# A change to a kernel

A Trainium2 kernel in raw Bass. Each change is traced through the code before it is run; then its result is given, and at the end why.

## The inputs

From the reference program:

~~~python
D_MODEL = 1024
BATCH = 1
SEQ = 1024
DEPTH = 1
DEC_BATCH = 8
DEC_SEQ = 1
PAST_LEN = 1024
PAGE_SIZE = 128
A_HEADS = 4
A_DK = 128
A_DV = 128
A_WIDTH = A_HEADS * A_DK
A_CHUNK = 64
B_WIDTH = 512
B_BLOCKS = 8
B_BW = B_WIDTH // B_BLOCKS
CONV_W = 4
LRU_C = 8.0
C_HEADS = 8
C_KV_HEADS = 2
C_GROUP = C_HEADS // C_KV_HEADS
C_DH = 64
C_WIDTH = C_HEADS * C_DH
CMP_LEN = 32
CMP_STRIDE = 16
SLC_BLK = 64
SLC_TOPN = 16
WINDOW = 512
Q_BLK = 128
SLC_QBLK = 32
ROPE_THETA = 10000.0
ATT_SCALE = C_DH ** -0.5
N_BRANCH = 3
BR_WIDTH = 512
C_KV_COLS = 6 * C_KV_HEADS * C_DH
IN_SIZES = (A_WIDTH, A_WIDTH, A_WIDTH, A_WIDTH, B_WIDTH, B_WIDTH, C_WIDTH, C_KV_COLS, 3 * C_HEADS, C_WIDTH, N_BRANCH * D_MODEL)
N_IN = sum(IN_SIZES)
ALPHA = (2 * DEPTH) ** 0.25
BETA = (8 * DEPTH) ** -0.25
LN_EPS = 1e-5
NEG_INF = -1e30
FORCED_SCORE = 1e9
kernel_name = 'hybrid_hgrn2_rglru_nsa_decoder_step'
~~~

The reference program's inputs, by name, type and shape:

~~~text
x_prompt: float32 [1, 1024, 1024]
x_sample: float32 [8, 1, 1024]
c_prompt: float32 [1, 1024]
c_sample: float32 [8, 1024]
cache_nsa_kv: float32 [1, 80, 128, 4, 2, 64]
page_table: int32 [8, 8]
state_win_kv: float32 [1, 8, 512, 2, 2, 64]
state_hgrn: float32 [1, 8, 4, 128, 128]
state_rglru: float32 [1, 8, 512]
state_conv: float32 [1, 8, 3, 512]
ada_w: float32 [1, 1024, 3072]
ada_b: float32 [1, 3072]
w_in: float32 [1, 1024, 7960]
a_lb: float32 [1, 512]
a_norm_g: float32 [1, 512]
b_conv_w: float32 [1, 4, 512]
b_conv_b: float32 [1, 512]
b_gate_a_w: float32 [1, 8, 64, 64]
b_gate_a_b: float32 [1, 512]
b_gate_x_w: float32 [1, 8, 64, 64]
b_gate_x_b: float32 [1, 512]
b_lambda: float32 [1, 512]
c_cmp_pos: float32 [1, 2, 32, 64]
c_cmp_w1: float32 [1, 2, 2048, 64]
c_cmp_w2: float32 [1, 2, 64, 64]
w_branch: float32 [1, 3, 512, 1024]
w_out: float32 [1, 1024, 1024]
ln_g: float32 [1, 1024]
ln_b: float32 [1, 1024]
~~~

## The kernel

This version passes the check below. Parts that the changes do not touch are left out, as marked.

~~~python
import concourse.bass as bass
from concourse import mybir
F32 = mybir.dt.float32
F32R = mybir.dt.float32r
BF16 = mybir.dt.bfloat16
I32 = mybir.dt.int32
ALU = mybir.AluOpType
ACT = mybir.ActivationFunctionType
AX = mybir.AxisListType.X
MUL, ADD, SUB, MAX, MIN = ALU.mult, ALU.add, ALU.subtract, ALU.max, ALU.min
P = 128
D = 1024
KT = D // P
NS = 8
T = 1024
NT = T // P
TC = NS + T
CH = TC // 3
W = 512
HD = 64
NCMP = 63
C0 = 4 * W + 2 * W
CKV = C0 + W
CCG = CKV + 768
CCZ = CCG + 24
CMG = CCZ + W
ALPHA = 2.0 ** 0.25
EPS = 1e-5
SCALE = HD ** -0.5
NEG = -1e30
LRU_C = 8.0
LEVELS = [64, 32, 16, 8, 4, 2, 1]
ND = 6
XR = 128 * 2
BASE = 16512
END = (229368 - BASE) // 4
O_H = 0
O_G = O_H + 2 * KT * TC
O_CS = O_G + 1272
O_RAW = O_CS + 2328
O_W = O_RAW + 3 * 1024
O_F = O_W + 8192
# ... lines 43 to 60 left out
    def rope(pos):
        ang = (pos.astype(np.float32)[:, None] * inv[None, :]).astype(np.float32)
        c, s = np.cos(ang), np.sin(ang)
        return np.concatenate([c, c, s, -s], 1).astype(np.float32)
# ... lines 65 to 82 left out
class Ring:
    def __init__(self, nc, ctx, name, slots):
        self.full = ctx.enter_context(nc.semaphore(name + "_full"))
        self.free = ctx.enter_context(nc.semaphore(name + "_free"))
        self.p, self.c = 0, 0
        self.p0, self.c0 = 0, 0
        self.pslots = self.cslots = slots
    def restart_filling(self, slots):
        self.p0, self.pslots = self.p, slots
    def restart_emptying(self, slots):
        self.c0, self.cslots = self.c, slots
    def acquire(self, eng):
        if self.p - self.p0 >= self.pslots:
            eng.wait_ge(self.free, self.p - self.pslots + 1)
        self.p += 1
        return (self.p - self.p0 - 1) % self.pslots
    def take(self, eng):
        self.c += 1
        eng.wait_ge(self.full, self.c)
        return (self.c - self.c0 - 1) % self.cslots
class Steps:
    def __init__(self, eng, own):
        self.eng, self.own, self.n = eng, own, {}
    def fire(self, ins, sem):
        ins.then_inc(sem, 1)
        self.n[sem.name] = self.n.get(sem.name, 0) + 1
        return self.n[sem.name]
    def mark(self, sem):
        self.eng.sem_inc(sem, 1)
        self.n[sem.name] = self.n.get(sem.name, 0) + 1
    def __call__(self, ins, sem=None):
        sem = sem or self.own
        self.eng.wait_ge(sem, self.fire(ins, sem))
# ... lines 116 to 131 left out
UNITS = w_units()
U_CZ, U_A, U_B, U_M, U_O = 6, 8, 16, 20, 44
def attention_units():
    u = []
    for t in range(NT):
        u.append((0, t, 0, 0, 0, 4))
        for k in (1, 2):
            for hh in range(4):
                for g in range(2):
                    n = t + 1 if k == 1 else min(t + 1, 5)
                    u.append((k, t, hh, g, t + 1 - n, n))
    return u
AU = attention_units()
def score_banks(u):
    return [u % 4] if AU[u][1] < 4 else [2 * (u % 2), 2 * (u % 2) + 1]
def scores_before(u):
    users = [w for w in range(max(0, u - 4), u) if set(score_banks(w)) & set(score_banks(u))]
    return users[-1] if users else None
def scores_due(u):
    def ahead(w):
        return min(w + 2, len(AU) - 1) if w + 2 < len(AU) and AU[w + 2][1] < 4 else min(w + 1, len(AU) - 1)
    first = ahead(u - 1) + 1 if u else 1
    return range(first, ahead(u) + 1)
def layer_program(nc, ctx, a, o):
    def sb(name, off, shape, dt=F32, parts=P):
        n = 1
        for x in shape:
            n *= x
        size = n * (2 if dt == BF16 else 4)
        assert 4 * off + size <= 4 * END, (name, off, size)
        t = nc.alloc_sbuf_tensor_at(name, [parts] + list(shape), dt, offset=BASE + 4 * off)
        return t[tuple([slice(None)] * (len(shape) + 1))]
    def sem(name):
        return ctx.enter_context(nc.semaphore(name))
    ps = ctx.enter_context(nc.psum_tensor("ps", [P, 8, 512], F32))
    H = [sb("h_hi", O_H, [KT, TC], F32R), sb("h_lo", O_H + KT * TC, [KT, TC], F32R)]
    Hf = [x.bitcast(F32) for x in H]
    G = sb("const_g", O_G, [GN])
    ID = G[:, 0:128]
    o_ = O_G + GN
    MOD = sb("mod", o_, [24, 9]); o_ += 216
    PRM = sb("prm", o_, [60]); o_ += 64
    CST = sb("cst", o_, [4, 32]); o_ += 128
    G3 = sb("g3", o_, [NT, 24]); o_ += 192
    SM = sb("sm", o_, [2, 24]); o_ += 48
    NM = sb("nm", o_, [8]); o_ += 8
    CW = sb("cw", o_, [24]); o_ += 24
    PB = sb("posbias", o_, [2]); o_ += 8
    C8 = sb("c8", o_, [8]); o_ += 8
    LN = sb("ln", o_, [32]); o_ += 32
    KP = sb("pages", o_, [64], I32); o_ += 64
    POST = sb("post", o_, [64]); o_ += 64
    assert o_ <= O_CS, o_
    CS = sb("cs", O_CS, [1816], parts=NS)
    CSR = sb("csr", O_CS + 1816, [512], parts=NS)
    RAW = sb("w_raw", O_RAW, [3, 4, 256])
    WS = [[sb("w%d_%s" % (i, x), O_W + 4096 * i + 2048 * j, [8, 256], F32R) for j, x in enumerate(("hi", "lo"))]
          for i in range(2)]
    WX = [[sb("w%d_%s" % (i, x), O_F + 12384 + 4096 * (i - 2) + 2048 * j, [8, 256], F32R)
           for j, x in enumerate(("hi", "lo"))] for i in (2, 3)]
    def wslot(u):
        if u < U_O:
            return WS[u % 2]
        return (WS + WX)[u - U_O]
    XIN = sb("xin", O_F, [NT, D])
    ADW = sb("adw", O_F + 8192, [4, 8, 256])
    ADG = sb("adg", O_F, [4, 8, 256])
    HRAW = sb("hraw", O_F + 16384, [2, T])
    o_ = O_F + 18432
    XS = sb("xs", o_, [D], parts=NS)
    C9 = sb("c9", o_ + 1024, [D], parts=9)
    PRMR = sb("prmr", o_ + 2048, [P], parts=60)
    CSTR = sb("cstr", o_ + 2176, [W], parts=32)
    CT = sb("ct", O_F + 20224 + 1536, [8, 9])
    HRS = sb("hrs", o_ + 2760, [8, 8])
    POSR = sb("posr", o_ + 2832, [2, HD], parts=64)
    KV = sb("kv", O_F, [NT, 768])
    KTT = sb("kt", O_F + 6144, [4, T])
    QRT = sb("qrt", O_F + 10240, [4, T])
    CC = sb("const_c", O_F + 14336, [1792])
    QT = sb("qt", O_F + 16128, [4, T])
    o_ = O_F + 20224
    QTOK = sb("qtok", o_, [512])
    QRTOK = sb("qrtok", o_ + 512, [512])
    RTA = sb("rta", o_ + 1024, [256])
    RTB = sb("rtb", o_ + 1280, [256])
    HKV = sb("hkv", o_, [2, P])
    KCB = sb("kcb", o_ + 256, [P])
    PBA = sb("pba", o_ + 960, [2, P])
    CGT = sb("cgt", O_F + 5 * 768, [TC], parts=24)
    VCB = sb("vcb", o_ + 384, [P])
    W2B = sb("w2b", o_ + 512, [2, P])
    W1B = sb("w1b", O_W, [2, 32, P])
    PR = sb("pr", O_W, [3, 1024])
    PT = sb("pt", O_W + 3072, [2, 1024])
    SC = sb("sc", O_W + 5120, [512])
    TO = sb("to", O_W + 5632, [2, 512])
    W1S = sb("w1s", O_W + 6144, [2, 16, HD])
    o_ = O_F
    PG = sb("pg", o_, [2, 8, 256]); o_ += 4096
    PGC = sb("pgc", o_, [2, 4, 512]); o_ += 4096
    WR = sb("wr", o_, [2, 4, 256]); o_ += 2048
    CMT = sb("cmt", o_, [2, 2, 512]); o_ += 2048
    KST = sb("kst", o_, [T]); o_ += 1024
    KWT = sb("kwt", o_, [512]); o_ += 512
    O_SRW = o_
    SRW = sb("srw", o_, [1040], parts=8); o_ += 1040
# ... lines 239 to 241 left out
    HKS = sb("hks", o_, [2, 2 * NCMP], parts=64); o_ += 256
    KCS = sb("kcs", o_, [64]); o_ += 64
    VCS = sb("vcs", o_, [P], parts=64); o_ += 128
    PCS = sb("pcs", o_, [72], parts=8); o_ += 72
    SEL = sb("sel", o_, [112], parts=8); o_ += 112
    QBD = sb("qbd", o_, [2, 64]); o_ += 128
    NKT = sb("nkt", o_, [8]); o_ += 8
    PTS = sb("pts", o_, [112]); o_ += 112
    OTS = sb("ots", o_, [3, 64]); o_ += 192
# ... lines 251 to 254 left out
    NVR = sb("nvr", o_, [2, P], parts=1); o_ += 256
    assert o_ <= O_F + 16128
    EXQ = sb("exq", O_SRW, [512], parts=64)
    QROW = sb("qrow", O_SRW + 512, [2, P], parts=64)
    YF = sb("yf", O_F, [4, TC])
    SGZ = sb("sgz", O_F + 4128, [2, 512])
    YTK = sb("ytk", O_F + 5152, [2, 512])
    o_ = O_F + 6176
    CGX = sb("cgx", o_, [24], parts=64)
    GX = sb("gx", o_ + 24, [3], parts=64)
    CZX = sb("czx", o_ + 32, [512], parts=64)
    CZ1 = sb("cz1", o_ + 544, [64], parts=64)
    CZ2 = sb("cz2", o_ + 608, [64], parts=64)
    OSB = sb("osb", o_ + 672, [3, 64], parts=64)
    YSM = sb("ysm", o_ + 864, [512], parts=64)
    o_ = O_F
    LM = sb("lm", o_, [8, P], BF16); o_ += 512
    RM = sb("rm", o_, [T], BF16); o_ += 512
    ONES = sb("ones", o_, [P]); o_ += 128
    AS = []
# ... lines 275 to 279 left out
    XQ = sb("xq", o_, [2, 9, XR]); o_ += 2 * 9 * XR
    DD = sb("dd", o_, [ND, XR]); o_ += ND * XR
    EL = sb("el", o_, [2, 2]); o_ += 8
    SGA = sb("sga", o_, [TC]); o_ += TC
    MSK = sb("msk", o_, [8, P]); o_ += 1024
    STA = sb("sta", o_, [P]); o_ += 128
    KOT = sb("kot", o_, [2, P]); o_ += 256
    YA = sb("ya", o_, [TC]); o_ += TC
    assert o_ <= END, o_ - END
    CA = sb("const_a", O_F + 1152 + 5280, [2176])
    STS = sb("sts", O_CS, [NS, P])
    OT = sb("ot", O_CS + 1024, [TC])
    ATT = sb("att", O_CS + 2056, [2, P])
    YH = [sb("y_hi", O_F, [4, TC], F32R), sb("y_lo", O_F + 4 * TC, [4, TC], F32R)]
    o_ = O_F + 8 * TC
    BXP = sb("bxp", o_, [2, 8 + 3 + T]); o_ += 2 * 1040
    BZ = sb("bz", o_, [2, TC]); o_ += 2 * TC
    BU = sb("bu", o_, [2, TC]); o_ += 2 * TC
    BR = sb("br", o_, [TC]); o_ += TC
    BI = sb("bi", o_, [TC]); o_ += TC
    BA = sb("ba", o_, [TC]); o_ += TC
    BT = sb("bt", o_, [TC]); o_ += TC
    BHS = sb("bhs", o_, [TC]); o_ += TC
    GWB = sb("gwb", o_, [2, 2, P]); o_ += 512
    OCO = sb("oco", o_, [2, 32]); o_ += 64
    OCR = sb("ocr", o_, [4, P], parts=32); o_ += 512
    assert o_ <= END, o_ - END
    ACC = sb("acc", O_F + 8 * TC, [8, TC])
    o_ = O_F + 16 * TC
    SGM = sb("sgm", O_CS, [2, TC])
    TMM = sb("tmm", o_, [CH]); o_ += CH
    YST = sb("yst", o_, [TC * 2]); o_ += 2 * TC
    assert o_ <= END, o_ - END
    GB = sb("gb", O_CS, [D])
    GSR = sb("gsr", O_CS + 1024, [D], parts=9)
    XRL = sb("xrl", O_F, [3, D])
    RR = sb("rr", O_F + 3072, [2, D])
    YY = sb("yy", O_F + 5120, [2, D])
    LNG = sb("lng", O_F + 7168, [D])
    LNB = sb("lnb", O_F + 8192, [D])
    BST = sb("bst", O_F + 9216, [2, 6])
    BAG = sb("bag", O_F + 9232, [4])
    scratch = [nc.dram_tensor("y_spill%d" % n, [P, 4, TC], F32, kind="Internal").ap() for n in range(2)]
    win = a["w_in"][0]
    const_g, const_c, const_a = a["const_g"], a["const_c"], a["const_a"]
    ld = {n: sem("ld_" + n) for n in ("g", "x", "cc", "w1", "lng", "sts", "yst")}
    adw_in = [sem("adw_in%d" % i) for i in range(4)]
    w1_first, w1_before = adw_in[3], 48
    raw_in = [sem("raw_in%d" % i) for i in range(3)]
    gw_in = [sem("gw_in%d" % i) for i in range(2)]
# ... lines 330 to 336 left out
    kv_out = []
    def ring(name, slots):
        return Ring(nc, ctx, name, slots)
    ev = {}
    def e(name):
        if name not in ev:
            ev[name] = sem(name)
        return ev[name]
    halves_before = [0]
    for u in UNITS:
        halves_before.append(halves_before[-1] + u[2])
    act3 = ring("xt", 6)
    hraw_ring = ring("hraw", 2)
    p1 = ring("p1", 4)
    tq = ring("tq", 2)
    tr = ring("tr", 2)
    ta = ring("ta", 1)
    tv = ring("tv", 1)
    sa = ring("sa", 2)
    sv = ring("sv", 1)
    pz = ring("pz", 4)
    tz = ring("tz", 2)
    pq = ring("pq", 2)
    pf = ring("pf", 2)
    y_sent = [sem("y_sent%d" % i) for i in range(2)]
    yp = o["y_prompt"][0].rearrange("(t p) d -> p t d", p=P)
    def y_out(sp, t):
        sp.wait_ge(e("y_ready"), t + 1)
        if t:
            sp.dma_start(yp[:, t - 1], YY[:, t % 2]).then_inc(y_sent[t % 2], 16)
        else:
            sp.dma_start(o["y_sample"].rearrange("b t d -> (b t) d"), YY[0:8, 0]).then_inc(y_sent[0], 16)
    def yc_transposes(pe, t):
        pe.wait_ge(e("yc_tok"), t)
        b = tz.acquire(pe)
        for i in range(4):
            last = nc.tensor.transpose(ps[:, 4 + b, P * i:P * i + P], YTK[:, (t - 1) % 2, P * i:P * i + P], ID)
        last.then_inc(tz.full, 1)
    def yc_out(act, st, t):
        q = tz.take(act)
        st(nc.scalar.activation(YF[:, :, NS + P * (t - 1):NS + P * t], ps[:, 4 + q, :].rearrange("p (c t) -> p c t", c=4), ACT.Copy), tz.free)
    def a_items(h):
        plan = "F P0 P1 R0 P2 R1 P3 P4 R2 P5 R3 P6 P7 R4 P8 S R5 P9 R6 P10 R7 N P11".split()
        return [(x[0], int(x[1:] or 0)) for x in plan if (x[0] == "P" and h < 4) or (x[0] != "P" and h > 0)]
    block = ctx.enter_context(nc.Block())
    @block.sync
    def _(sp):
        total = [0]
        def out_dma(dst, src):
            sp.dma_start(dst, src).then_inc(outs, 16)
            total[0] += 16
# ... lines 388 to 401 left out
        adv = a["ada_w"][0].rearrange("(k p) n -> p k n", p=P)
        xv = a["x_prompt"][0].rearrange("(t p) d -> p t d", p=P)
        for i in range(8):
            if i >= 4:
                sp.wait_ge(e("ada_used"), i - 3)
            sp.dma_start(ADW[:, i % 4], adv[:, :, 256 * i:256 * i + 256]).then_inc(adw_in[i % 4], 16)
            sp.dma_start(XIN[:, i], xv[:, i]).then_inc(ld["x"], 16)
        half = [0]
        def load_half(u, hf):
            name, runs, nh = UNITS[u]
            n = half[0]
            half[0] += 1
            if n >= 3:
                sp.wait_ge(half_split, n - 2)
            c = 0
            for col, w in runs:
                if name.startswith("br"):
                    src = a["w_branch"][0, int(name[2])].rearrange("(k p) n -> p k n", p=P)[:, :, col:col + w]
                elif name == "out":
                    src = a["w_out"][0].rearrange("(k p) n -> p k n", p=P)[:, 4 * hf:4 * hf + 4, col:col + w]
                else:
                    src = win.rearrange("(k p) n -> p k n", p=P)[:, 4 * hf:4 * hf + 4, col:col + w]
                sp.dma_start(RAW[:, n % 3, :, c:c + w], src).then_inc(raw_in[n % 3], 16)
                c += w
        def load_unit(u):
            for hf in range(UNITS[u][2]):
                load_half(u, hf)
        load_unit(0)
        load_unit(1)
        sp.wait_ge(act3.full, 16)
        for i in range(4):
            sp.dma_start(ADG[:, i], adv[:, :, 2 * D + 256 * i:2 * D + 256 * i + 256]).then_inc(adw_in[i], 16)
        sp.wait_ge(e("h_ready"), 1)
        sp.dma_start(CC, const_c).then_inc(ld["cc"], 16)
        for u in range(2, 6):
            load_unit(u)
        def load_w1(c, sem_):
            for h in range(2):
                hp = slice(64 * h, 64 * h + 64)
                sp.dma_start(W1B[hp, c, :, hp], a["c_cmp_w1"][0, c].rearrange("(j d) o -> d j o", d=HD)).then_inc(sem_, 16)
# ... lines 442 to 470 left out
            def page(j):
                i = sp.value_load(KP[0:1, 8 * b + j:8 * b + j + 1], min_val=0, max_val=npool - 1)
                return cache[bass.ds(i, 1)]
# ... lines 474 to 505 left out
        def head_out(h):
            sp.wait_ge(e("ya_done"), h + 1)
            sp.dma_start(scratch[1][:, h], YA).then_inc(spilled, 16)
            out_dma(o["hgrn_sample"][0, :, h].rearrange("b k v -> k b v"), STS)
            out_dma(o["hgrn_prompt"][0, 0, h], STA)
            sp.wait_ge(outs, total[0])
            sp.wait_ge(spilled, 16 * (h + 2))
            sp.sem_inc(e("a_free"), 1)
            if h < 3:
                sp.dma_start(STS, a["state_hgrn"][0, :, h + 1].rearrange("b k v -> k b v")).then_inc(ld["sts"], 16)
# ... lines 516 to 546 left out
        for m in range(3):
            def y_in(hf):
                n = 2 * (m - 1) + hf
                if n:
                    sp.wait_ge(e("yst_used"), n)
                else:
                    sp.wait_ge(outs, total[0])
                sp.dma_start(YST, scratch[2 - m][:, 2 * hf:2 * hf + 2].rearrange("p c t -> p (c t)")).then_inc(ld["yst"], 16)
            for i in range(8):
                if m and i == 0:
                    y_in(0)
                if m or i > 1:
                    load_unit(U_M + 8 * m + i)
                if m and i == 0:
                    y_in(1)
        load_unit(U_O)
        sp.wait_ge(e("acc_split"), 1)
        for t in (LNG, a["ln_g"]), (LNB, a["ln_b"]):
            sp.dma_start(t[0], t[1][0:1].to_broadcast([P, D])).then_inc(ld["lng"], 16)
        for u in range(U_O + 1, U_O + 4):
            load_unit(u)
        for t in range(9):
            if t >= 3:
                sp.wait_ge(e("x_used"), t - 2)
            if t:
                sp.dma_start(XRL[:, t % 3], xv[:, t - 1]).then_inc(adw_in[t % 3], 16)
            else:
                sp.dma_start(XRL[0:8, 0], a["x_sample"].rearrange("b t d -> (b t) d")).then_inc(adw_in[0], 16)
            if t >= 2:
                y_out(sp, t - 2)
# ... lines 577 to 582 left out
    def _(pool):
        st = Steps(pool, own["pool"])
        n = [0]
        arrived = [0, 0, 0]
        def split_unit(u):
            for hf in range(UNITS[u][2]):
                split_half(u, hf)
# ... lines 590 to 627 left out
        def differences(h, q):
            S = AS[h % 2]
# ... lines 630 to 669 left out
    def _(pe):
        mm = nc.tensor.matmul
        def split_product(out, wt, ht, ks, wcols, hcols, w_is_lhs):
            last = None
            n = len(ks)
            for i, k in enumerate(ks):
                for j, (x, y) in enumerate(((0, 0), (0, 1), (1, 0))):
                    wa, ha = wt[x][:, k, wcols], ht[y][:, k, hcols]
                    l, r = (wa, ha) if w_is_lhs else (ha, wa)
                    last = mm(out, lhsT=l, rhs=r, start=(i == 0 and j == 0), stop=(i == n - 1 and j == 2))
            return last
        def weights(u):
            pe.wait_ge(half_split, halves_before[u + 1])
        def drain(*rings):
            for r in rings:
                if r.p:
                    pe.wait_ge(r.free, r.p)
        pe.wait_ge(ld["g"], (2 + 1 + 7 + 2 + 2) * 16)
        nc.tensor.transpose(ps[:, 7, 0:60], PRMR, ID[0:60, 0:60])
        for j in range(4):
            nc.tensor.transpose(ps[:, 7, 64 + 32 * j:96 + 32 * j], CSTR[:, P * j:P * j + P], ID[0:32, 0:32])
        for k in range(8):
            last = nc.tensor.transpose(ps[:, 7, 192 + 9 * k:201 + 9 * k], C9[:, P * k:P * k + P], ID[0:9, 0:9])
        last = nc.tensor.transpose(ps[:, 7, 448:512], POSR.rearrange("p h d -> p (h d)"), ID[0:64, 0:64])
        last.then_inc(e("cols_psum"), 1)
        pe.wait_ge(e("ct_ready"), 1)
        def modulation(i):
            pe.wait_ge(adw_in[i % 4], 16 * (i // 4 + 1))
            for j in (2 * i, 2 * i + 1):
                for k in range(8):
                    last = mm(ps[:, 6, 9 * j:9 * j + 9], lhsT=ADW[:, i % 4, k, P * (j % 2):P * (j % 2) + P],
                              rhs=CT[:, k, :], start=(k == 0), stop=(k == 7))
            last.then_inc(e("ada_used"), 1)
        for i in range(8):
            modulation(i)
        pe.wait_ge(ld["x"], 9 * 16)
        for d in range(8):
            dc = slice(P * d, P * d + P)
            last = nc.tensor.transpose(ps[:, 7, 320 + 8 * d:328 + 8 * d], XS[:, dc], ID[0:8, 0:8])
        last.then_inc(e("cols_psum"), 1)
        for d in range(8):
            dc = slice(P * d, P * d + P)
            for hf in range(2):
                b = act3.acquire(pe)
                for t in range(4):
                    last = nc.tensor.transpose(ps[:, b, P * t:P * t + P], XIN[:, 4 * hf + t, dc], ID)
                last.then_inc(act3.full, 1)
        drain(act3)
        pe.wait_ge(e("h_ready"), 1)
        def tok_cols(t):
            return slice(0, P) if t == 0 else slice(NS + P * (t - 1), NS + P * t)
        def transpose_q(t):
            pe.wait_ge(e("q_tok"), t)
            b = tq.acquire(pe)
            for i in range(4):
                last = nc.tensor.transpose(ps[:, 4 + b, P * i:P * i + P], QTOK[:, P * i:P * i + P], ID)
            last.then_inc(tq.full, 1)
            pe.wait_ge(e("q_roped"), t)
            b = tr.acquire(pe)
            for i in range(4):
                last = nc.tensor.transpose(ps[:, 6 + b, P * i:P * i + P], QRTOK[:, P * i:P * i + P], ID)
            last.then_inc(tr.full, 1)
        weights(1)
        for t in range(9):
            b = p1.acquire(pe)
            for half in range(2):
                last = split_product(ps[:, b, 256 * half:256 * half + 256], wslot(half), H, range(8),
                                     slice(0, 256), tok_cols(t), False)
            last.then_inc(p1.full, 1)
            if t >= 2:
                transpose_q(t - 1)
        pe.wait_ge(p1.full, 9)
        pe.sem_inc(w_used, 2)
        transpose_q(8)
        def transpose_k(u, t):
            if u == 3:
                pe.wait_ge(e("kv_tok"), t)
                b = tq.acquire(pe)
                for i in range(2):
                    last = nc.tensor.transpose(ps[:, 4 + b, P * i:P * i + P], KV[:, t - 1, P * i:P * i + P], ID)
                last.then_inc(tq.full, 1)
            else:
                c = 256 if u == 4 else 512
                pe.wait_ge(e("k_roped"), 8 * (u - 4) + t)
                b = tr.acquire(pe)
                nc.tensor.transpose(ps[:, 6 + b, 0:P], KV[:, t - 1, c:c + P], ID).then_inc(tr.full, 1)
        b = p1.acquire(pe)
        for j in range(8):
            if j % 2 == 0:
                pe.wait_ge(adw_in[j // 2], 48)
            for k in range(8):
                last = mm(ps[:, b, 9 * j:9 * j + 9], lhsT=ADG[:, j // 2, k, P * (j % 2):P * (j % 2) + P],
                          rhs=CT[:, k, :], start=(k == 0), stop=(k == 7))
        last.then_inc(p1.full, 1)
        weights(2)
        for c in range(3):
            b = p1.acquire(pe)
            last = split_product(ps[:, b, 0:CH], wslot(2), H, range(8), slice(0, P), slice(CH * c, CH * c + CH), True)
            last.then_inc(p1.full, 1)
        pe.wait_ge(p1.full, p1.p)
        pe.sem_inc(w_used, 1)
        pe.wait_ge(p1.free, p1.p)
        b = p1.acquire(pe)
        for t in range(9):
            c0, n = (0, NS) if t == 0 else (NS + P * (t - 1), P)
            last = nc.tensor.transpose(ps[0:n, b, 24 * t:24 * t + 24], CGT[:, c0:c0 + n], ID[0:24, 0:24])
        last.then_inc(p1.full, 1)
        for u in range(3, 6):
            weights(u)
            for t in range(9):
                b = p1.acquire(pe)
                last = split_product(ps[:, b, 0:256], wslot(u), H, range(8), slice(0, 256), tok_cols(t), False)
                last.then_inc(p1.full, 1)
                if t >= 2:
                    transpose_k(u, t - 1)
            pe.wait_ge(p1.full, p1.p)
            pe.sem_inc(w_used, 1)
            transpose_k(u, 8)
# ... lines 788 to 828 left out
        def transposes(u):
            k, t, hh, g, k0, n = AU[u]
            pe.wait_ge(e("p_exp"), u + 1)
            for c in range(0, n, 4):
                rg = ta if c == 0 else tv
                rg.acquire(pe)
                bank = 4 if c == 0 else 5
                for i in range(min(4, n - c)):
                    last = nc.tensor.transpose(ps[:, bank, P * i:P * i + P], PR[:, u % 3, P * (c + i):P * (c + i) + P], ID)
                last.then_inc(rg.full, 1)
            need.append((ta.p, tv.p))
# ... lines 840 to 859 left out
        NU = len(AU)
# ... lines 861 to 872 left out
        for x in range(2):
            nc.tensor.transpose(ps[:, 2, 64 * x:64 * x + 64], QROW[:, x, :], ID[0:64, 0:64])
        nc.tensor.transpose(ps[:, 2, 128:136], CS[:, 768:896], ID[0:8, 0:8]).then_inc(e("q_cols"), 1)
        pe.wait_ge(e("q_bd"), 1)
        def page_transposes(b, groups):
# ... lines 878 to 890 left out
        def hidden(b):
            pe.wait_ge(sa.free, 4 * b + 2)
            pe.wait_ge(sv.free, 3 * b + 2)
            if b:
                pe.wait_ge(e("s_gelu"), b)
            for c in range(2):
                for j in range(16):
                    last = mm(ps[0:64, 3, 128 * c:128 * c + 2 * NCMP], lhsT=W1S[:, c, j, :],
                              rhs=CMT[:, c, :, j:j + 8 * (NCMP - 1) + 1:8], start=(j == 0), stop=(j == 15))
            last.then_inc(e("s_hid"), 1)
# ... lines 901 to 904 left out
        for b in range(NS):
# ... lines 906 to 938 left out
            for i in range(3):
                nc.tensor.transpose(ps[:, 7, 484 + 8 * i:492 + 8 * i], PW8[:, P * i:P * i + P], ID[0:8, 0:8])
            nc.tensor.transpose(ps[:, 6, 0:8], PW8[:, 384:512], ID[0:8, 0:8]).then_inc(e("s_pt"), 1)
            pe.wait_ge(e("s_pts"), b + 1)
            mm(ps[:, 6, 8:16], lhsT=VCS[0:NCMP, :], rhs=PTS[0:NCMP, 0:8], start=True, stop=True)
# ... lines 944 to 974 left out
        def feature_group(rg, bank0, wt, wcols):
            for c in range(3):
                b = rg.acquire(pe)
                last = split_product(ps[:, bank0 + b, 0:CH], wt, H, range(8), wcols, slice(CH * c, CH * c + CH), True)
                last.then_inc(rg.full, 1)
# ... lines 980 to 1000 left out
        def a_levels(h, c):
            S = AS[h % 2]
# ... lines 1003 to 1014 left out
            if i >= 1:
                pe.wait_ge(e("kot_ready"), i)
            nc.tensor.transpose(ps[:, 2, 0:P], XQ[:, q % 2, 8, cc], ID).then_inc(e("kot_full"), 1)
        def a_output(h, c):
            S = AS[h % 2]
# ... lines 1020 to 1032 left out
        def a_sample(h):
            S = AS[h % 2]
# ... lines 1035 to 1046 left out
        def a_norm(h):
            for c in range(3):
                b = pf.acquire(pe)
                if c == 0:
                    pe.wait_ge(e("sq_ready"), h + 1)
                mm(ps[:, 3 + b, 0:CH], lhsT=ONES, rhs=YA[:, CH * c:CH * c + CH], start=True, stop=True).then_inc(pf.full, 1)
# ... lines 1053 to 1076 left out
        def columns_out(j):
            pe.wait_ge(e("oc_cols"), j + 1)
            nc.tensor.transpose(ps[0:20, 6, P * j:P * j + P], OCO[:, j % 2, 0:20], ID).then_inc(e("oc_rows"), 1)
        for j in range(5):
            if j < 4:
# ... lines 1082 to 1092 left out
            if j < 4:
                feature_group(act3, 0, wslot(U_B + j), slice(P, 2 * P))
                pe.wait_ge(act3.full, act3.p)
                pe.sem_inc(w_used, 1)
            if j >= 2:
# ... lines 1098 to 1101 left out
        for m in range(3):
            for dp in range(4):
                u = U_M + 8 * m + 2 * dp
                weights(u)
                for i in range(2):
                    feature_group(act3, 0, wslot(u), slice(P * i, P * i + P))
                    if i == 0:
                        continue
                    pe.wait_ge(act3.full, act3.p)
                    pe.sem_inc(w_used, 1)
                    weights(u + 1)
# ... lines 1113 to 1116 left out
                    for x in range(2):
                        for c in range(3):
                            b = tv.acquire(pe)
                            last = split_product(ps[:, 4 + b, 0:CH], wslot(u + 1), YH, range(4), slice(P * x, P * x + P),
                                                 slice(CH * c, CH * c + CH), True)
# ... lines 1122 to 1124 left out
                if dp == 3:
                    pe.sem_inc(e("y_used"), 1)
        drain(act3, tv)
        tv.restart_filling(4)
        for j in range(8):
            last = nc.tensor.transpose(ps[0:9, 6 + j // 4, P * (j % 4):P * (j % 4) + P], MOD[:, 16 + j, :], ID)
        last.then_inc(e("gate_psum"), 1)
        pe.wait_ge(e("gate_sbuf"), 1)
        for q in range(2):
            last = mm(ps[:, 4 + q, :], lhsT=ID[0:9, 8:9].to_broadcast([9, P]), rhs=GSR[:, 512 * q:512 * q + 512], start=True, stop=True)
        last.then_inc(e("gate_psum"), 1)
        pe.wait_ge(e("gate_sbuf"), 2)
        pe.wait_ge(e("acc_split"), 1)
        for t in range(9):
            for q in range(4):
                if t == 0:
                    weights(U_O + q)
                if q % 2 == 0:
                    b = tv.acquire(pe)
                last = split_product(ps[:, b, 256 * (q % 2):256 * (q % 2) + 256], wslot(U_O + q), H, range(8), slice(0, 256), tok_cols(t), False)
                if q % 2:
                    last.then_inc(tv.full, 1)
    @block.scalar
    def _(act):
        st = Steps(act, own["act"])
        A = nc.scalar.activation
        CP = ACT.Copy
# ... lines 1152 to 1162 left out
        for t in range(9):
# ... lines 1164 to 1166 left out
            else:
                if t == 1:
                    act.wait_ge(e("h_ready"), 1)
                if t >= 2:
                    act.wait_ge(e("q_roped"), t - 1)
# ... lines 1172 to 1174 left out
                st(A(dst, src, CP), e("q_tok"))
                st.mark(p1.free)
            if t >= 2:
                q = tq.take(act)
                st(A(QT[:, :, P * (t - 2):P * (t - 1)], ps[:, 4 + q, :].rearrange("p (h c) -> p h c", h=4), CP), tq.free)
        q = tq.take(act)
        st(A(QT[:, :, P * 7:P * 8], ps[:, 4 + q, :].rearrange("p (h c) -> p h c", h=4), CP), tq.free)
        def k_out(t):
            q = tq.take(act)
            st(A(KTT[:, 0:2, P * (t - 1):P * t], ps[:, 4 + q, 0:256].rearrange("p (h c) -> p h c", h=2), CP), tq.free)
        b = p1.take(act)
        for j in range(8):
            st(A(MOD[:, 16 + j, :], ps[:, b, 9 * j:9 * j + 9], ACT.Identity, bias=PRM[:, 16 + j:17 + j]), p1.free if j == 7 else None)
        for c in range(3):
            b = p1.take(act)
            st(A(CGT[:, CH * c:CH * c + CH], ps[0:24, b, 0:CH], CP), p1.free)
        b = p1.take(act)
        st(A(CS[:, 1280:1304], ps[0:8, b, 0:24], CP))
        st(A(G3, ps[:, b, 24:216].rearrange("p (t c) -> p t c", t=8), ACT.Sigmoid), p1.free)
        for u in range(3, 6):
            c = (u - 3) * 256
# ... lines 1196 to 1213 left out
        def exps(u):
            k, t, hh, g, k0, n = AU[u]
            act.wait_ge(e("nm_ready"), u + 1)
            if u >= 3:
                act.wait_ge(e("pv_done"), u - 2)
            if k == 0:
                st(A(PR[:, u % 3, 0:512], SC, ACT.Exp, scale=SCALE), e("p_exp"))
            else:
                s = score_banks(u)[0]
                src = ps[:, s:s + 2, :].rearrange("p b c -> p (b c)")[:, 0:P * n]
                st(A(PR[:, u % 3, 0:P * n], src, ACT.Exp, bias=NM[:, u % 4:u % 4 + 1], scale=SCALE,
                     accum_out=SM[:, t % 2, 8 * k + 2 * hh + g:8 * k + 2 * hh + g + 1]), e("p_exp"))
        def ta_out(u):
            n = min(4, AU[u][5])
            ta.take(act)
            if u >= 2:
                act.wait_ge(e("pv_done"), u - 1)
            st(A(PT[:, u % 2, 0:P * n], ps[:, 4, 0:P * n], CP), ta.free)
# ... lines 1232 to 1238 left out
        def keys_out(b, i):
            if b and i == 0:
                act.wait_ge(e("s_hid"), b)
            if b and i == 2:
                act.wait_ge(e("s_scored"), b)
            q = sa.take(act)
            st(A(dsts[i], ps[:, q, :], CP), sa.free)
# ... lines 1246 to 1278 left out
        def a_group(h, i):
            S = AS[h % 2]
# ... lines 1281 to 1306 left out
        def a_exps(h, q):
            S = AS[h % 2]
# ... lines 1309 to 1320 left out
        def a_key(i):
            act.wait_ge(e("kot_full"), i + 1)
            if i >= 2:
                act.wait_ge(e("chunk_full"), i - 1)
            st(A(KOT[:, i % 2], ps[:, 2, 0:P], CP), e("kot_ready"))
        def a_norm(h):
            act.wait_ge(e("ot_ready"), h + 1)
            if h:
                act.wait_ge(e("a_free"), h)
            st(A(YA, OT, ACT.Square), e("sq_ready"))
            for c in range(3):
                b = pf.take(act)
                st(A(YA[:, CH * c:CH * c + CH], ps[:, 3 + b, 0:CH], ACT.Ln, bias=G[:, GEPS:GEPS + 1], scale=1.0 / P), pf.free)
            st(A(YA, YA, ACT.Exp, scale=-0.5), e("rms_ready"))
# ... lines 1335 to 1402 left out
    def _(v):
        st = Steps(v, own["dve"])
        V = nc.vector
        tt, ts, stt, cp = V.tensor_tensor, V.tensor_scalar, V.scalar_tensor_tensor, V.tensor_copy
        def bc(x, shape):
            return x.to_broadcast(shape)
        v.wait_ge(e("cols_psum"), 1)
        st(cp(PRM, ps[:, 7, 0:60]))
        st(cp(POST, ps[:, 7, 448:512]))
        st(cp(CST, ps[:, 7, 64:192].rearrange("p (j c) -> p j c", j=4)))
        st(cp(CT, ps[:, 7, 192:264].rearrange("p (k c) -> p k c", k=8)), e("ct_ready"))
        v.wait_ge(e("lam_ln"), 1)
        st(ts(LN[:, 20:24], PRM[:, 56:60], -1.0, 0.0, MUL, MAX))
        st(tt(LN[:, 20:24], LN[:, 20:24], LN[:, 16:20], ADD))
        st(V.tensor_scalar_mul(C8[:, 0:4], LN[:, 20:24], -LRU_C))
        st(V.tensor_scalar_mul(C8[:, 4:8], LN[:, 20:24], LRU_C), e("prm8_ready"))
        v.wait_ge(e("ada_used"), 8)
        st(tt(MOD[:, 0:16, :], ps[:, 6, 0:144].rearrange("p (j c) -> p j c", c=9), bc(PRM[:, 0:16].unsqueeze(2), [P, 16, 9]), ADD))
        st(V.tensor_scalar_add(MOD[:, 8:16, :], MOD[:, 8:16, :], 1.0), e("mod_ready"))
        v.wait_ge(e("cols_psum"), 2)
        st(tt(HRS, ps[:, 7, 320:384].rearrange("p (d b) -> p d b", d=8), MOD[:, 8:16, 0:8], MUL))
        st(tt(HRS, HRS, MOD[:, 0:8, 0:8], ADD))
        st(cp(H[0][:, :, 0:8], HRS))
        st(tt(H[1][:, :, 0:8], HRS, Hf[0][:, :, 0:8], SUB))
        for d in range(8):
            s = hraw_ring.take(v)
            st(cp(H[0][:, d, NS:TC], HRAW[:, s, :]))
            st(tt(H[1][:, d, NS:TC], HRAW[:, s, :], Hf[0][:, d, NS:TC], SUB), hraw_ring.free)
        st.mark(e("h_ready"))
        def rope(dst, src, tab, n, sem_, parts=P):
            x = src.rearrange("p (h d) -> p h d", d=HD)
            y = dst.rearrange("p (h d) -> p h d", d=HD)
            ta_ = RTA[0:parts, 0:64 * n].rearrange("p (h d) -> p h d", d=HD)
            tb_ = RTB[0:parts, 0:64 * n].rearrange("p (h d) -> p h d", d=HD)
            tab = tab.unsqueeze(1)
            st(tt(ta_, x, bc(tab[:, :, 0:64], [parts, n, 64]), MUL))
            st(tt(tb_, x, bc(tab[:, :, 64:128], [parts, n, 64]), MUL))
            st(tt(y[:, :, 0:32], ta_[:, :, 0:32], tb_[:, :, 32:64], ADD))
            st(tt(y[:, :, 32:64], ta_[:, :, 32:64], tb_[:, :, 0:32], ADD), sem_)
        def qr_out(t):
            q = tr.take(v)
            st(cp(QRT[:, :, P * (t - 1):P * t], ps[:, 6 + q, :].rearrange("p (h c) -> p h c", h=4)), tr.free)
        v.wait_ge(ld["cc"], 16)
        for t in range(1, 9):
# ... lines 1447 to 1449 left out
            tab = CC[:, P * (t - 1):P * t]
            rope(QRTOK[:, 0:256], QTOK[:, 0:256], tab, 4, None)
            rope(QRTOK[:, 256:512], QTOK[:, 256:512], tab, 4, e("q_roped"))
            if t >= 2:
                qr_out(t - 1)
        qr_out(8)
        for u in (4, 5):
            c = 256 * (u - 3)
            def kr_out(t):
                q = tr.take(v)
                st(cp(KTT[:, u - 2, P * (t - 1):P * t], ps[:, 6 + q, 0:P]), tr.free)
            for t in range(1, 9):
                v.wait_ge(e("kv_tok"), 8 * (u - 3) + t)
                rope(KV[:, t - 1, c:c + P], KV[:, t - 1, c:c + P], CC[:, P * (t - 1):P * t], 2, e("k_roped"))
                if t >= 2:
                    kr_out(t - 1)
            kr_out(8)
        tab = G[0:8, GRP:GRP + 128]
        rope(CSR[:, 0:256], CS[:, 0:256], tab, 4, None, 8)
        rope(CSR[:, 256:512], CS[:, 256:512], tab, 4, None, 8)
        rope(CS[:, 768:896], CS[:, 768:896], tab, 2, None, 8)
        rope(CS[:, 1024:1152], CS[:, 1024:1152], tab, 2, e("cs_roped"), 8)
        st.mark(e("kv_done"))
# ... lines 1473 to 1490 left out
        NU = len(AU)
# ... lines 1492 to 1511 left out
        def tv_out(u):
            n = AU[u][5]
            if n > 4:
                tv.take(v)
                if u >= 2:
                    v.wait_ge(e("pv_done"), u - 1)
                st(cp(PT[:, u % 2, 512:P * n], ps[:, 5, 0:P * (n - 4)]), tv.free)
            if AU[u][0] == 0:
                t = AU[u][1]
                v.wait_ge(e("p_exp"), u + 1)
                st(V.reduce_sum(SM[:, t % 2, 0:8], PR[:, u % 3, 0:512].rearrange("p (h c) -> p h c", c=64), AX))
# ... lines 1523 to 1568 left out
        def keys_out(b, i):
            if b and i == 0:
                v.wait_ge(e("s_hid"), b)
            if b and i == 2:
                v.wait_ge(e("s_scored"), b)
            q = sv.take(v)
            st(cp(dsts[i], ps[:, 2 + q, :]), sv.free)
# ... lines 1576 to 1662 left out
        def a_group(h, i):
            S = AS[h % 2]
            c = i % 3
            cc = slice(CH * c, CH * c + CH)
            if i < 3 or i >= 9:
                n = 6 * h + (i if i < 3 else i - 6)
                v.wait_ge(e("sg_ready"), n + 1)
                st(tt(S["q" if i < 3 else "z"][:, cc], SGA[:, cc], ps[:, n % 2, 0:CH], MUL), pq.free)
            if i == 5:
                v.wait_ge(e("sp_ready"), h + 1)
                st(stt(S["b"], in0=S["b"], scalar=0.0, in1=SGA, op0=MIN, op1=SUB), e("a_lf"))
                st(V.tensor_tensor_scan(S["b"][:, NS:TC], RM, S["b"][:, NS:TC], 0.0, MUL, ADD), e("a_scan"))
        def a_factors(h, q):
            S = AS[h % 2]
# ... lines 1677 to 1690 left out
                    def r4(y):
                        return y.rearrange("p (n two m) -> p n two m", two=2, m=m)
# ... lines 1693 to 1700 left out
        def a_att(h, c):
            natt[0] += 1
            i = 8 * h + c
            v.wait_ge(e("att_full"), natt[0])
            st(tt(MSK, ps[:, 5:7, :].rearrange("p b (l t) -> p (b l) t", t=P), LM, MUL), e("att_masked"))
            if i >= 2:
                v.wait_ge(e("chunk_full"), i - 1)
            st(V.reduce_sum(ATT[:, i % 2], MSK.rearrange("p l t -> p t l"), AX), e("att_ready"))
        def a_chunk(h, c):
            i = 8 * h + c
            v.wait_ge(e("chunk_full"), i + 1)
            if c == 0 and h:
                v.wait_ge(e("a_free"), h)
            st(cp(OT[:, NS + P * c:NS + P * c + P], ps[:, 7, P:2 * P]))
            if c == 0:
                st(cp(STA, ps[:, 7, 2 * P:3 * P]), e("s_ready"))
            else:
                st(stt(STA, in0=STA, scalar=EL[:, (4 * h + c // 2) % 2, c % 2:c % 2 + 1], in1=ps[:, 7, 2 * P:3 * P], op0=MUL, op1=ADD), e("s_ready"))
        def a_sample(h):
            S = AS[h % 2]
            st(ts(LN[:, 0:8], S["k"][:, 0:8], -1.0, 1.0, MUL, ADD))
            v.wait_ge(ld["sts"], 16 * (h + 1))
            st(tt(STS, STS, bc(LN[:, 0:8].unsqueeze(2), [P, 8, P]), MUL))
            natt[0] += 1
            v.wait_ge(e("att_full"), natt[0])
            st(tt(MSK, ps[:, 5:7, :].rearrange("p b (l t) -> p (b l) t", t=P), bc(S["k"][:, 0:8].unsqueeze(2), [P, 8, P]), MUL), e("att_masked"))
            st(tt(STS, STS, MSK, ADD), e("sts_done"))
            v.wait_ge(e("os_full"), h + 1)
            st(cp(OT[:, 0:8], ps[:, 7, 384:392]), e("os_read"))
        def a_norm(h):
            v.wait_ge(e("sq_ready"), h + 1)
            st(stt(OT, in0=OT, scalar=PRM[:, 24 + h:25 + h], in1=AS[h % 2]["z"], op0=MUL, op1=MUL))
            v.wait_ge(e("rms_ready"), h + 1)
            st(tt(YA, OT, YA, MUL), e("ya_done"))
# ... lines 1735 to 1768 left out
        def b_rows(j):
            v.wait_ge(e("oc_rows"), j + 1)
            st(cp(OCR[0:20, j], ps[0:20, 6, P * j:P * j + P]))
# ... lines 1772 to 1804 left out
        for m in range(3):
# ... lines 1806 to 1815 left out
            for dt in range(8):
                v.wait_ge(e("sgm_ready"), n + 1)
                for c in range(3):
# ... lines 1819 to 1823 left out
                    else:
                        st(tt(TMM, SGM[:, n % 2, cc], src, MUL), tv.free)
                        st(tt(ACC[:, dt, cc], ACC[:, dt, cc], TMM, ADD))
                st.mark(e("sg_used"))
                n += 1
        v.wait_ge(e("y_used"), 3)
        for d in range(8):
            v.wait_ge(e("acc_high"), d + 1)
            st(tt(H[1][:, d], ACC[:, d], Hf[0][:, d], SUB))
        st.mark(e("acc_split"))
        v.wait_ge(e("gate_psum"), 1)
        st(cp(GSR, ps[0:9, 6:8, :].rearrange("p b c -> p (b c)")), e("gate_sbuf"))
        v.wait_ge(e("gate_psum"), 2)
        st(cp(GB, ps[:, 4:6, :].rearrange("p b c -> p (b c)")), e("gate_sbuf"))
        v.wait_ge(ld["lng"], 32)
        tv.restart_emptying(4)
        for t in range(9):
            r = P if t else NS
            gate = GB if t else GSR[0:8]
            rr, yy, xx = RR[0:r, t % 2], YY[0:r, t % 2], XRL[0:r, t % 3]
            for q in range(2):
                b = tv.take(v)
                st(tt(rr[:, 512 * q:512 * q + 512], gate[:, 512 * q:512 * q + 512], ps[0:r, b, :], MUL), tv.free)
            v.wait_ge(adw_in[t % 3], 48 + 16 * (t // 3 + 1))
            st(stt(rr, in0=xx, scalar=ALPHA, in1=rr, op0=MUL, op1=ADD), e("x_used"))
            for q in range(2):
                st(V.bn_stats(BST[0:r, q], rr[:, 512 * q:512 * q + 512]))
# ... lines 1851 to 1860 left out
_INS = ["x_prompt", "x_sample", "c_prompt", "c_sample", "cache_nsa_kv", "page_table", "state_win_kv", "state_hgrn",
# ... lines 1862 to 1864 left out
_OUTS = [("y_prompt", (1, T, D)), ("y_sample", (NS, 1, D)), ("nsa_kv_prompt", (1, 1, T, 4, 2, HD)),
# ... lines 1866 to 1869 left out
def kernel(**inputs):
# ... lines 1871 to 1879 left out
    for n, x in given.items():
        arrays["in_" + n] = x
        ins[n] = nc.dram_tensor("in_" + n, x.shape, mybir.dt.from_np(x.dtype), kind="ExternalInput").ap()
    for n, shape in _OUTS:
        outs[n] = nc.dram_tensor("out_" + n, shape, F32, kind="ExternalOutput").ap()
# ... lines 1885 to 1889 left out
~~~

## The check

Each version is built for the chip and then run in the instruction-level simulator with its race detector on. The run must end, and the outputs must be finite and agree with the reference within bounds. A version can fail by a data race, a semaphore race, a deadlock, NaN or inf, wrong values, a read of memory that it has not written, or a refusal by the build. The simulator fills memory that was never written with NaN and refuses most reads of bytes that still belong to an earlier tile.

## Change 1, to the kernel above

~~~diff
--- before.py
+++ after.py
@@ -202,6 +202,9 @@
     C9 = sb("c9", o_ + 1024, [D], parts=9)
     PRMR = sb("prmr", o_ + 2048, [P], parts=60)
     CSTR = sb("cstr", o_ + 2176, [W], parts=32)
+    MODR = sb("mod_rows", O_F + 16384, [2 * D], parts=9)
+    GROW = sb("gate_rows", O_F + 16384, [D], parts=9)
+    GBI = sb("gate_bias", O_F + 16384 + 1024, [D], parts=9)
     CT = sb("ct", O_F + 20224 + 1536, [8, 9])
     HRS = sb("hrs", o_ + 2760, [8, 8])
     POSR = sb("posr", o_ + 2832, [2, HD], parts=64)
@@ -320,6 +323,7 @@
     BST = sb("bst", O_F + 9216, [2, 6])
     BAG = sb("bag", O_F + 9232, [4])
     scratch = [nc.dram_tensor("y_spill%d" % n, [P, 4, TC], F32, kind="Internal").ap() for n in range(2)]
+    gate_rows = nc.dram_tensor("gate_rows_dram", [9, D], F32, kind="Internal").ap()
     win = a["w_in"][0]
     const_g, const_c, const_a = a["const_g"], a["const_c"], a["const_a"]
     ld = {n: sem("ld_" + n) for n in ("g", "x", "cc", "w1", "lng", "sts", "yst")}
@@ -345,7 +349,7 @@
     halves_before = [0]
     for u in UNITS:
         halves_before.append(halves_before[-1] + u[2])
-    act3 = ring("xt", 6)
+    act3 = ring("xt", 4)
     hraw_ring = ring("hraw", 2)
     p1 = ring("p1", 4)
     tq = ring("tq", 2)
@@ -405,6 +409,9 @@
             if i >= 4:
                 sp.wait_ge(e("ada_used"), i - 3)
             sp.dma_start(ADW[:, i % 4], adv[:, :, 256 * i:256 * i + 256]).then_inc(adw_in[i % 4], 16)
+            if i < 4:
+                sp.dma_start(XIN[:, i], xv[:, i]).then_inc(ld["x"], 16)
+        for i in range(4, 8):
             sp.dma_start(XIN[:, i], xv[:, i]).then_inc(ld["x"], 16)
         half = [0]
         def load_half(u, hf):
@@ -432,9 +439,12 @@
         for i in range(4):
             sp.dma_start(ADG[:, i], adv[:, :, 2 * D + 256 * i:2 * D + 256 * i + 256]).then_inc(adw_in[i], 16)
         sp.wait_ge(e("h_ready"), 1)
+        sp.dma_start(GBI, a["ada_b"][0:1, 2 * D:3 * D].to_broadcast([9, D])).then_inc(adw_in[0], 16)
         sp.dma_start(CC, const_c).then_inc(ld["cc"], 16)
         for u in range(2, 6):
             load_unit(u)
+        sp.wait_ge(e("gate_row"), 1)
+        sp.dma_start(gate_rows, GROW).then_inc(adw_in[0], 16)
         def load_w1(c, sem_):
             for h in range(2):
                 hp = slice(64 * h, 64 * h + 64)
@@ -561,6 +571,9 @@
                     y_in(1)
         load_unit(U_O)
         sp.wait_ge(e("acc_split"), 1)
+        sp.wait_ge(adw_in[0], 80)
+        sp.dma_start(GB, gate_rows[8:9].to_broadcast([P, D])).then_inc(ld["lng"], 16)
+        sp.dma_start(GSR, gate_rows).then_inc(ld["lng"], 16)
         for t in (LNG, a["ln_g"]), (LNB, a["ln_b"]):
             sp.dma_start(t[0], t[1][0:1].to_broadcast([P, D])).then_inc(ld["lng"], 16)
         for u in range(U_O + 1, U_O + 4):
@@ -695,13 +708,21 @@
         pe.wait_ge(e("ct_ready"), 1)
         def modulation(i):
             pe.wait_ge(adw_in[i % 4], 16 * (i // 4 + 1))
+            if i >= 2:
+                pe.wait_ge(e("mod_row"), i - 1)
+            for k in range(8):
+                last = mm(ps[0:9, 4 + i % 2, 0:256], lhsT=CT[:, k, :], rhs=ADW[:, i % 4, k, :], start=(k == 0), stop=(k == 7))
+            last.then_inc(e("ada_used"), 1)
+        def modulation_columns(i):
+            pe.wait_ge(e("mod_row"), i + 1)
             for j in (2 * i, 2 * i + 1):
-                for k in range(8):
-                    last = mm(ps[:, 6, 9 * j:9 * j + 9], lhsT=ADW[:, i % 4, k, P * (j % 2):P * (j % 2) + P],
-                              rhs=CT[:, k, :], start=(k == 0), stop=(k == 7))
-            last.then_inc(e("ada_used"), 1)
+                last = nc.tensor.transpose(ps[:, 6, 9 * j:9 * j + 9], MODR[:, P * j:P * j + P], ID[0:9, 0:9])
+            last.then_inc(e("cols_psum"), 1)
         for i in range(8):
             modulation(i)
+            if i:
+                modulation_columns(i - 1)
+        modulation_columns(7)
         pe.wait_ge(ld["x"], 9 * 16)
         for d in range(8):
             dc = slice(P * d, P * d + P)
@@ -753,14 +774,13 @@
                 pe.wait_ge(e("k_roped"), 8 * (u - 4) + t)
                 b = tr.acquire(pe)
                 nc.tensor.transpose(ps[:, 6 + b, 0:P], KV[:, t - 1, c:c + P], ID).then_inc(tr.full, 1)
-        b = p1.acquire(pe)
-        for j in range(8):
-            if j % 2 == 0:
-                pe.wait_ge(adw_in[j // 2], 48)
-            for k in range(8):
-                last = mm(ps[:, b, 9 * j:9 * j + 9], lhsT=ADG[:, j // 2, k, P * (j % 2):P * (j % 2) + P],
-                          rhs=CT[:, k, :], start=(k == 0), stop=(k == 7))
-        last.then_inc(p1.full, 1)
+        for j in range(2):
+            b = p1.acquire(pe)
+            for x in range(2):
+                pe.wait_ge(adw_in[2 * j + x], 48)
+                for k in range(8):
+                    last = mm(ps[0:9, b, 256 * x:256 * x + 256], lhsT=CT[:, k, :], rhs=ADG[:, 2 * j + x, k, :], start=(k == 0), stop=(k == 7))
+            last.then_inc(p1.full, 1)
         weights(2)
         for c in range(3):
             b = p1.acquire(pe)
@@ -1126,14 +1146,6 @@
                     pe.sem_inc(e("y_used"), 1)
         drain(act3, tv)
         tv.restart_filling(4)
-        for j in range(8):
-            last = nc.tensor.transpose(ps[0:9, 6 + j // 4, P * (j % 4):P * (j % 4) + P], MOD[:, 16 + j, :], ID)
-        last.then_inc(e("gate_psum"), 1)
-        pe.wait_ge(e("gate_sbuf"), 1)
-        for q in range(2):
-            last = mm(ps[:, 4 + q, :], lhsT=ID[0:9, 8:9].to_broadcast([9, P]), rhs=GSR[:, 512 * q:512 * q + 512], start=True, stop=True)
-        last.then_inc(e("gate_psum"), 1)
-        pe.wait_ge(e("gate_sbuf"), 2)
         pe.wait_ge(e("acc_split"), 1)
         for t in range(9):
             for q in range(4):
@@ -1182,9 +1194,10 @@
         def k_out(t):
             q = tq.take(act)
             st(A(KTT[:, 0:2, P * (t - 1):P * t], ps[:, 4 + q, 0:256].rearrange("p (h c) -> p h c", h=2), CP), tq.free)
-        b = p1.take(act)
-        for j in range(8):
-            st(A(MOD[:, 16 + j, :], ps[:, b, 9 * j:9 * j + 9], ACT.Identity, bias=PRM[:, 16 + j:17 + j]), p1.free if j == 7 else None)
+        act.wait_ge(e("h_ready"), 1)
+        for j in range(2):
+            b = p1.take(act)
+            st(A(GROW[:, 512 * j:512 * j + 512], ps[0:9, b, :], CP), p1.free)
         for c in range(3):
             b = p1.take(act)
             st(A(CGT[:, CH * c:CH * c + CH], ps[0:24, b, 0:CH], CP), p1.free)
@@ -1416,10 +1429,13 @@
         st(tt(LN[:, 20:24], LN[:, 20:24], LN[:, 16:20], ADD))
         st(V.tensor_scalar_mul(C8[:, 0:4], LN[:, 20:24], -LRU_C))
         st(V.tensor_scalar_mul(C8[:, 4:8], LN[:, 20:24], LRU_C), e("prm8_ready"))
-        v.wait_ge(e("ada_used"), 8)
+        for i in range(8):
+            v.wait_ge(e("ada_used"), i + 1)
+            st(cp(MODR[:, 256 * i:256 * i + 256], ps[0:9, 4 + i % 2, 0:256]), e("mod_row"))
+        v.wait_ge(e("cols_psum"), 9)
         st(tt(MOD[:, 0:16, :], ps[:, 6, 0:144].rearrange("p (j c) -> p j c", c=9), bc(PRM[:, 0:16].unsqueeze(2), [P, 16, 9]), ADD))
         st(V.tensor_scalar_add(MOD[:, 8:16, :], MOD[:, 8:16, :], 1.0), e("mod_ready"))
-        v.wait_ge(e("cols_psum"), 2)
+        v.wait_ge(e("cols_psum"), 10)
         st(tt(HRS, ps[:, 7, 320:384].rearrange("p (d b) -> p d b", d=8), MOD[:, 8:16, 0:8], MUL))
         st(tt(HRS, HRS, MOD[:, 0:8, 0:8], ADD))
         st(cp(H[0][:, :, 0:8], HRS))
@@ -1464,6 +1480,9 @@
                 if t >= 2:
                     kr_out(t - 1)
             kr_out(8)
+        v.wait_ge(p1.free, 11)
+        v.wait_ge(adw_in[0], 64)
+        st(tt(GROW, GROW, GBI, ADD), e("gate_row"))
         tab = G[0:8, GRP:GRP + 128]
         rope(CSR[:, 0:256], CS[:, 0:256], tab, 4, None, 8)
         rope(CSR[:, 256:512], CS[:, 256:512], tab, 4, None, 8)
@@ -1831,11 +1850,7 @@
             v.wait_ge(e("acc_high"), d + 1)
             st(tt(H[1][:, d], ACC[:, d], Hf[0][:, d], SUB))
         st.mark(e("acc_split"))
-        v.wait_ge(e("gate_psum"), 1)
-        st(cp(GSR, ps[0:9, 6:8, :].rearrange("p b c -> p (b c)")), e("gate_sbuf"))
-        v.wait_ge(e("gate_psum"), 2)
-        st(cp(GB, ps[:, 4:6, :].rearrange("p b c -> p (b c)")), e("gate_sbuf"))
-        v.wait_ge(ld["lng"], 32)
+        v.wait_ge(ld["lng"], 64)
         tv.restart_emptying(4)
         for t in range(9):
             r = P if t else NS
@@ -1844,7 +1859,7 @@
             for q in range(2):
                 b = tv.take(v)
                 st(tt(rr[:, 512 * q:512 * q + 512], gate[:, 512 * q:512 * q + 512], ps[0:r, b, :], MUL), tv.free)
-            v.wait_ge(adw_in[t % 3], 48 + 16 * (t // 3 + 1))
+            v.wait_ge(adw_in[t % 3], (80 if t % 3 == 0 else 48) + 16 * (t // 3 + 1))
             st(stt(rr, in0=xx, scalar=ALPHA, in1=rr, op0=MUL, op1=ADD), e("x_used"))
             for q in range(2):
                 st(V.bn_stats(BST[0:r, q], rr[:, 512 * q:512 * q + 512]))
~~~

### Trace

1. The diff in order.
- New names `MODR` (9 parts, 2048 words at O_F+16384), `GROW` (1024 words at O_F+16384), `GBI` (1024 words at O_F+17408), and DRAM `gate_rows`.
- `act3` goes from 6 slots to 4.
- SP: `XIN` 4..7 are loaded after all `ADW`. New `GBI` load after `h_ready` and `gate_rows` store after `gate_row`, both on `adw_in[0]`. Later, `GB` and `GSR` loads on `ld["lng"]`.
- PE: modulation writes rows into banks 4/5, then transposes to bank 6. The gate product gives rows in two `p1` slots. The tail gate transposes and products are removed.
- ACT: copies two `p1` slots to `GROW`.
- DVE: copies rows to `MODR`, signals `mod_row`, and waits `cols_psum` 9 and 10. It adds `GROW` + `GBI`, and waits `ld["lng"]` 64 and `adw_in[0]` from 80.

2. Modulation handshake. PE i=0 writes bank 4 and i=1 writes bank 5, then `modulation_columns(0)` waits `mod_row` 1. i=2 waits `mod_row` 1 before it reuses bank 4, and i=7 waits 6, which covers the copy of i=5 from bank 5. DVE waits `ada_used` i+1 before copy i. `cols_psum` starts at 1, gets 8 more to reach 9, and the XS transposes make it 10. DVE waits 9, then 10. Bank 6 is written by PE only until DVE reads it after 9. The counts agree and no cycle appears.

3. SP order. `ADW[4]` waits `ada_used` 1, which PE fires once `ADW[0]` has landed and DVE has no need of `XIN`. `ADW[7]` waits 4. `XIN` 4..7 follow, and PE waits `ld["x"]` 144 only after modulation. Could `ada_used` stall on `mod_row`? DVE first needs `cols_psum` 1 and `lam_ln`, and neither changed. It closes.

4. Legality. `ps[0:9, 4+i%2, 0:256]` takes lhsT `CT[:, k, :]` with 9 columns and rhs with 256 columns, 1 KiB of a 2 KiB bank. The transpose of `MODR` [9,128] with a 9x9 identity gives [128,9]. The gate rows fill 256x+256 ≤ 512 columns. The x=1 group has start=True in the same bank and quadrant as the finished x=0 group. The Trainium skill's PSUM page says that start clears bits and not data, so the finished columns stay.

5. `MODR` against `HRAW`. `MODR` fills 16384..18432, the same words as `HRAW` [2,1024]. HRAW data needs `MOD`, signalled by `mod_ready`, which follows `cols_psum` 9, the last transpose of `MODR`. The ACT producer lines are left out, so that wait is only inferred. XIN (0..8192) and ADW (8192..16384) do not reach it.

6. Who else owns words 16384..18432 from O_F once `h_ready` is up? `QT = sb("qt", O_F + 16128, [4, T])` has 4096 words, 16128..20224. `GROW` is therefore QT words 256..1280: head 0 columns 256..1023 and head 1 columns 0..255. `GBI` is QT words 1280..2304: head 1 columns 256..1023 and head 2 columns 0..255, on partitions 0..8. The original code placed nothing there in this phase.

7. Trace QT writes. ACT at t=2 runs `st(A(QT[:, :, P * (t - 2):P * (t - 1)], ...), tq.free)`, columns 0..127 of all four heads. Head 2 column 0 is word 2048, inside GBI. At t=4 it writes columns 256..383, so head 1 words 1280..1407 also hit GBI. The last copy is `P * 7:P * 8`.

8. Is the `GBI` DMA ordered with those writes? SP issues it after `wait_ge(e("h_ready"), 1)`. Its completion is only in `adw_in[0]`, awaited as 64 by DVE much later, after both rope loops. ACT's QT copy waits `tq.full`, which comes from PE after `q_tok`. That chain goes through `p1`, `weights(1)` and `h_ready`. Nothing in it waits for the count of 64 on `adw_in[0]`. SP issues CC next on the same queue, and DVE waits `ld["cc"]` 16 before its first `q_roped`, for which ACT waits before that copy. So no wait on `adw_in[0]` for `GBI` stands between the DMA write of GBI and the ACT write of QT[0:9, 2, 0:128]. The question stays open.

9. Values too. ACT's `act.wait_ge(e("h_ready"), 1)` followed by the copy into `GROW` overwrites QT heads 0 and 1, partitions 0..8, after QT is complete. DVE then adds GBI words that ACT has replaced with q values, so both the gate and the compressed queries would be wrong. The lines that read QT in `scores` are left out, but the gate alone is spoilt.

10. Semaphore `adw_in[0]`. ADW 0 and 4 give 32 and ADG[0] gives 48. GBI gives 64 after `h_ready` only, and `h_ready` comes from DVE splitting HRAW, which does not wait for ADG. PE waits `adw_in[0]` 48 after the nine q tiles. Both DMAs may be in flight, and the skill's DMA page warns that increments of two DMAs on one semaphore mix. The mix at 48 is a second concern, at a later wait.

11. Remaining counts. `p1.free` 11 is 9 q tiles plus 2 gate slots, which fits. The `gate_rows` store goes to 80 after `gate_row`, which followed 64. The XRL t=0 wait is 80+16=96, and t=1 is 48+16=64 on `adw_in[1]`. `ld["lng"]` has four loads, 64. `GB` and `GSR` loads follow `acc_split`, which comes after the last SGM reads by DVE. The removed `gate_sbuf` waits guarded only removed traffic; `drain(act3, tv)` stays. `act3` at 4 slots uses banks 0..3, clear of the new banks 4/5.

12. Weighing. A race at step 8 would be reached at ACT's t=2 copy, before the PE wait of step 10 and before any output comparison. No wait on the `GBI` count links the two sides. The semaphore mix ranks second and wrong values third. The forecast is failure, first as a data race between the `GBI` load and the `QT` writes.

Verdict before the run: it fails with a data race (chance of passing: 3 in 100).

### Result

The version read memory that it had not written, or went out of bounds.

~~~text
RuntimeError: Attempt to read data for sbuf tensor gate_bias_85 (id: 42) accessed memory that's potentially conflicting with
  - qt_93 (line 162, 
~~~

## Trying a fix

Steps 6 to 9 found it: the message's `gate_bias_85` is `GBI`, `qt_93` is `QT`, whose copies replaced its words before the addition; the rest is cut. `GROW` has the same overlap. Both move to later `KTT` space, with the addition earlier; a wait for 48 is added for step 10's concern.

~~~diff
--- before.py
+++ after.py
@@ -204,6 +204,6 @@
     CSTR = sb("cstr", o_ + 2176, [W], parts=32)
     MODR = sb("mod_rows", O_F + 16384, [2 * D], parts=9)
-    GROW = sb("gate_rows", O_F + 16384, [D], parts=9)
-    GBI = sb("gate_bias", O_F + 16384 + 1024, [D], parts=9)
+    GROW = sb("gate_rows", O_F + 9216, [D], parts=9)
+    GBI = sb("gate_bias", O_F + 8192, [D], parts=9)
     CT = sb("ct", O_F + 20224 + 1536, [8, 9])
     HRS = sb("hrs", o_ + 2760, [8, 8])
@@ -440,4 +440,5 @@
             sp.dma_start(ADG[:, i], adv[:, :, 2 * D + 256 * i:2 * D + 256 * i + 256]).then_inc(adw_in[i], 16)
         sp.wait_ge(e("h_ready"), 1)
+        sp.wait_ge(adw_in[0], 48)
         sp.dma_start(GBI, a["ada_b"][0:1, 2 * D:3 * D].to_broadcast([9, D])).then_inc(adw_in[0], 16)
         sp.dma_start(CC, const_c).then_inc(ld["cc"], 16)
@@ -1470,5 +1471,10 @@
                 qr_out(t - 1)
         qr_out(8)
+        v.wait_ge(p1.free, 11)
+        v.wait_ge(adw_in[0], 64)
+        st(tt(GROW, GROW, GBI, ADD), e("gate_row"))
         for u in (4, 5):
+            if u == 5:
+                v.wait_ge(adw_in[0], 80)
             c = 256 * (u - 3)
             def kr_out(t):
@@ -1481,7 +1487,4 @@
                     kr_out(t - 1)
             kr_out(8)
-        v.wait_ge(p1.free, 11)
-        v.wait_ge(adw_in[0], 64)
-        st(tt(GROW, GROW, GBI, ADD), e("gate_row"))
         tab = G[0:8, GRP:GRP + 128]
         rope(CSR[:, 0:256], CS[:, 0:256], tab, 4, None, 8)
~~~

Words 8192 to 10240 held `ADW[:, 0]`, dead at `h_ready`; `ADG` ends at 8192. `GBI` is used before `KTT[:, 2]` is written, and count 80 shows `GROW` stored before `KTT[:, 3]` is. The store comes after the loads of unit 5, which likely need only unit 2's slot released. The main risks are a cycle or a use of these words in left-out lines, and a fault that the read error hid. Chance of passing: 80 in 100.

The patched version passed the check.

The pass confirms that the new addresses, the earlier addition and the count of 80 before unit 5 agree with the program; the patched version was not run on a chip. The patch cures the overlap. It also adds an order: the `GBI` load, and what SP issues behind it, wait until `ADG[:, 0]` has landed. An existing semaphore other than `adw_in[0]` for `GBI` would avoid that. No run tested the added wait for 48 alone.

## Why change 1 failed

The deciding rule is the check's own: most reads of bytes that belong to another tile are refused, and the addition's read of `GBI` was one. Before the change no gate buffer lay in `QT`. ACT wrote the gate columns to `MOD`, which has words of its own, and took the bias from `PRM`, so the late `QT` copies could harm neither.

A chip would be harmed by the code's addresses: the `GROW` copy overwrites finished queries in `QT`, and if the bias lands first the add reads queries.

The trace in hindsight. Steps 6 to 9 reached the overlap. Step 12 went wrong: it ranked the `GBI` load against the `QT` writes first and did not weigh the simulator's refusal of foreign bytes. Step 9 had the deciding read, the addition of `GBI`, but filed it under wrong values. The run did not report the race that step 12 put first.

Step 10's concern was reported by no run, and PE's wait for 48 came before the addition that failed. An increment that a wait does not count is safe when it is ordered after the wait, or after the increments that the wait counted. In change 1 the `GBI` increment was ordered after neither. In the patched version SP waits for 48 first, so it comes after the increments that PE's wait counts.

To carry over. When a new buffer is laid at a fixed offset, list every buffer over those words from its first write to its last read. If another one is written over them in between, and these accesses are ordered, most later reads of the replaced bytes, unless they are written again first, are refused under this check as foreign bytes, even when wrong values are also present.
